# A change to a kernel

A Trainium2 kernel in raw Bass. Each change is traced through the code before it is run; then its result is given, and at the end why.

## The inputs

From the reference program:

~~~python
D_MODEL = 1024
BATCH = 1
SEQ = 256
DEPTH = 2
BRANCH_WIDTH = D_MODEL // 2
N_BRANCH = 3
POOL_WINDOWS = (2, 4, 8, 16)
POOL_GROUPS = len(POOL_WINDOWS)
POOL_WIDTH = BRANCH_WIDTH
POOL_GROUP_DIM = POOL_WIDTH // POOL_GROUPS
DA_HEAD_DIM = 64
DA_WIDTH = BRANCH_WIDTH
DA_HEADS = DA_WIDTH // (2 * DA_HEAD_DIM)
Q_BLOCK = 128
REL_BUCKETS = 32
REL_MAX_DIST = 128
RW_WIDTH = BRANCH_WIDTH
RW_HEAD_DIM = 64
RW_HEADS = RW_WIDTH // RW_HEAD_DIM
DECAY_RANK = 64
ICLR_RANK = 64
GATE_RANK = 128
RW_LOW = 2 * DECAY_RANK + 2 * ICLR_RANK + GATE_RANK
RW_SHIFT_WIDTH = 3 * RW_WIDTH + RW_LOW
RW_SPLITS = [RW_WIDTH, 2 * RW_WIDTH, 3 * RW_WIDTH,
             3 * RW_WIDTH + 2 * DECAY_RANK, 3 * RW_WIDTH + 2 * DECAY_RANK + 2 * ICLR_RANK]
GN_EPS = 64e-5
IN_SPLITS = [POOL_WIDTH, POOL_WIDTH + DA_WIDTH, POOL_WIDTH + 2 * DA_WIDTH,
             POOL_WIDTH + 3 * DA_WIDTH, POOL_WIDTH + 3 * DA_WIDTH + RW_SHIFT_WIDTH]
D_FF = 4 * D_MODEL
LN_EPS = 1e-5
GRID_W = 64
def setup_inputs(seed=0):
    out = dict(first_inputs(seed))
    for name, value in second_inputs(seed + 1).items():
        if name != "x":
            out[name + "_2"] = value
    return out
def setup_inputs(seed=0):
    import zlib
    import numpy as np
    out = dict(_drawn_inputs(seed))
    spreads = {}
    factors = {'ln0_b': 3.689,
     'pool_scale': 8.0,
     'da_lambda': 3.172,
     'da_subln_g': 8.0,
     'rw_w2': 8.0,
     'rw_a0': 8.0,
     'rw_k_k': 8.0,
     'rw_k_a': 8.0,
     'rw_r_k': 2.945,
     'rw_gn_g': 8.0,
     'rw_gn_b': 27.86,
     'b_gate': 8.0,
     'ln1_b': 3.308,
     'ln2_b': 3.36,
     'ada_b_2': 3.361,
     'norm_mix_g_2': 2.691,
     'attn_sinks_2': 64.0,
     'ssm_conv_b_2': 24.165,
     'ssm_D_2': 129.488,
     'ssm_norm_g_2': 3.747,
     'norm_ffn_g_2': 2.74}
    for name, (base, spread) in spreads.items():
        noise = np.random.default_rng([zlib.crc32(name.encode()), seed]).standard_normal(out[name].shape)
        drawn = base * np.exp(spread * noise) if base else spread * noise
        out[name] = __import__('jax').numpy.asarray(drawn.astype(out[name].dtype))
    for name, factor in factors.items():
        out[name] = (out[name] * factor).astype(out[name].dtype)
    return out
~~~

## The kernel

This version passes the check below. Parts that the changes do not touch are left out, as marked.

~~~python
from contextlib import ExitStack
import math
import numpy as np
import concourse.bass as bass
import concourse.mybir as mybir
F32 = mybir.dt.float32
ALU = mybir.AluOpType
ACT = mybir.ActivationFunctionType
AX = mybir.AxisListType
P = 128
T = 256
NT = T // P
D = 1024
KT = D // P
DEPTH = 2
# ... lines 16 to 29 left out
NBANK = 8
HB = 64
C_ID, C_ONE, C_BON, C_MSK, C_LVL, C_SCN, C_POOL, C_IDC, C_SEL = 0, 128, 256, 384, 896, 1664, 2176, 4224, 4288
# ... lines 33 to 44 left out
NF2 = FF2 // P
DI = 2 * D
NG = 8
SH = 32
O_XS, O_B, O_C, O_DT = DI, 2 * DI, 2 * DI + D, 2 * DI + 2 * D
# ... lines 50 to 57 left out
def build(nc, io):
    with ExitStack() as ctx:
        MEM = ctx.enter_context(nc.sbuf_tensor("MEM", [P, 53200], F32))
        PS = ctx.enter_context(nc.psum_tensor("PS", [P, NBANK, 512], F32))
        sems = {}
        def S(name):
            if name not in sems:
                sems[name] = ctx.enter_context(nc.semaphore(name))
            return sems[name]
        cursor = [0]
        def mem(*shape, at=None):
            n = int(np.prod(shape))
            if at is None:
                at = cursor[0]
                cursor[0] += n
            assert at + n <= 53200, (at, n)
            ap = MEM[:, at:at + n]
            if len(shape) == 2:
                ap = ap.rearrange("p (a b) -> p a b", b=shape[1])
            elif len(shape) == 3:
                ap = ap.rearrange("p (a b c) -> p a b c", b=shape[1], c=shape[2])
            elif len(shape) == 4:
                ap = ap.rearrange("p (a b c d) -> p a b c d", b=shape[1], c=shape[2], d=shape[3])
            elif len(shape) == 5:
                ap = ap.rearrange("p (a b c d e) -> p a b c d e", b=shape[1], c=shape[2], d=shape[3], e=shape[4])
            return ap
        RING = mem(NSLOT, SLAB)
        CST = mem(5248)
# ... lines 86 to 142 left out
        R2B = R2A + 2048 + 400 + NPV2
# ... lines 144 to 150 left out
        TKV = mem(6, 64, at=R1 + 4368)
        CTOK = mem(NT, D, at=R2A)
        ROWS2 = mem(2, D, at=R2B + 8446)
        XN = mem(4, D, at=R2B)
        XT2 = mem(KT, 2 * T, at=R2B + 4096)
        QF = mem(8, 2 * T, at=R2B + 8192)
# ... lines 157 to 169 left out
        QS = OA[:, :, 0:P]
        TM2 = mem(2, 512, at=R2B + 32000)
        HID2 = mem(NF2, 2 * T, at=R2B + 8192)
        WSUM = mem(2, 4, 4, P, at=R2B)
        HSUM = mem(3, NF2 // 2, T, at=R2B + 19456)
        XSUM = mem(4, 4, T, at=R2B + 27904)
        E1 = mem(2, T, at=R2B + 32000)
        U2 = mem(T, at=R2B + 32512)
        U3 = mem(T, at=R2B + 32768)
        U4 = mem(T, at=R2B + 33024)
        UPR = mem(4, T, at=R2B + 33280)
        DSUM = mem(2, 4, 2, T, at=R2B)
        D1, D2, D3, D4, DA1, DA2 = [mem(NT, T, at=R2B + 4096 + 512 * i) for i in range(6)]
        NS = mem(2, 4, 2, T, at=R2B)
        N1, N2, N3, N4, NA, NB = [mem(T, at=R2B + 4096 + 256 * i) for i in range(6)]
        XS = mem(4, 2 * T, at=R2B)
        CU = mem(2, 2 * T, at=R2B + 2048)
        W2 = mem(NT, 4, P, at=R2B + 3072)
        XTK = mem(2, 4, T, at=R2B + 8192)
        ZZ = mem(4, T, at=R2B + 10240)
        CV = mem(2, 2, T + 2, at=R2B + 11264)
# ... lines 191 to 219 left out
        ident = CST[:, C_ID:C_ID + P]
# ... lines 221 to 241 left out
        SC = SM[:, 353:369].rearrange("p (k t) -> p k t", k=KT)
# ... lines 243 to 250 left out
        hist, prods = [], {}
        n_read = {"act": 0, "dve": 0}
        eaten = {"act": 0, "dve": 0}
        def filled(eng, by, key):
            n, who, rv = prods[key]
# ... lines 256 to 258 left out
            eng.wait_ge(S("bank_filled"), n + 1)
            return PS[:, n % NBANK, :]
        def peek(eng, key):
            n, who, rv = prods[key]
            eng.wait_ge(S("bank_filled"), n + 1)
            return PS[:, n % NBANK, :]
        def bank_of(key):
            n, by, rv = prods[key]
            return PS[:, n % NBANK, :]
        def emptied(eng, key):
            n, who, rv = prods[key]
            eng.wait_ge(S("bank_read_by_" + who), rv)
        slabs = []
        normed_before = {0: 0, 1: 4, 2: 8, 3: 12, 4: 14}
        STREAMS = {0: (1, 0), 1: (0, 1), 2: (1, 0), 3: (0,), 4: (0,)}
        RMS_TILES = {n: [NT * t + q for t in ts for q in range(NT)] for n, ts in STREAMS.items()}
        tiled_at = {(1, 0): 1, (1, 1): 2, (1, 2): 3, (1, 3): 4, (2, 2): 5, (2, 3): 5, (2, 0): 6, (2, 1): 6, (3, 0): 7, (3, 1): 8, (4, 0): 9, (4, 1): 10}
# ... lines 276 to 282 stand in the diff
        narrow_at = []
        seven_at = []
        SEVENS = [(0, "qk", s) for s in (4, 0, 1, 2, 3)] + [(l, kind, s) for l in range(2) for s in range(NF2 // 2) for kind in ("fg", "fu") if s or kind == "fu"]
        def sevens_of(l, kinds):
            return [i for i, e in enumerate(SEVENS) if e[0] == l and e[1] in kinds]
# ... lines 288 to 291 left out
        def _(pe):
            def take(key, by):
                n = len(hist)
                if n >= NBANK:
                    _, who, rv = prods[hist[n - NBANK]]
                    pe.wait_ge(S("bank_read_by_" + who), rv)
                n_read[by] += 1
                hist.append(key)
                assert key not in prods, key
                prods[key] = (n, by, n_read[by])
                return PS[:, n % NBANK, :]
            def done(ins):
                ins.then_inc(S("bank_filled"), 1)
            def open_slab(src, kt, cols):
                s = len(slabs)
                slabs.append([src, kt, cols, None])
                pe.wait_ge(S(f"slab_loaded{s % NSLOT}"), 16 * (s // NSLOT + 1))
                return RING[:, s % NSLOT, 0:kt * cols].rearrange("p (k n) -> p k n", k=kt)
            def close_slab(after=None):
                slabs[-1][3] = after or ("bank_filled", len(hist))
            def a_slab(w, c0, cols=256):
                return open_slab(w.rearrange("(k p) n -> p k n", p=P)[:, :, c0:c0 + cols], KT, cols)
            def b_slab(w, k0, c0, n=4):
                return open_slab(w[k0 * P:(k0 + n) * P, c0:c0 + 512].rearrange("(k p) n -> p k n", p=P), n, 512)
            def channels(w, c0, cols, keys, by):
                W = a_slab(w, c0, cols)
                for c, key in enumerate(keys):
                    bank = take(key, by[c])
                    for k in range(KT):
                        ins = pe.matmul(bank[:, 0:T], W[:, k, c * P:(c + 1) * P], XT[:, k, :], start=k == 0, stop=k == KT - 1)
                    done(ins)
                close_slab()
# ... lines 324 to 331 left out
            used = [0]
            def wide(w, src, nk, keyf, nt=NT, between=None, second=None, by_token=False, midway=None, turn=None):
                for half in range(2):
                    banks = []
                    for t in range(nt):
                        if half and t and turn is not None:
                            early = turn_banks(turn, 0) if turn != 3 + 2 * DEPTH else normed_banks(0)
                        banks.append(take(keyf(half, t), "dve"))
                    for s, k0 in enumerate(range(0, nk, 4)):
# ... lines 341 to 344 left out
                        last = k0 + n == nk
# ... lines 346 to 364 left out
                        if not last:
                            ins.then_inc(S("slab_used"), 1)
# ... lines 367 to 376 left out
            def turn_normed(n, which=None):
                for t in which or STREAMS[n]:
                    pe.wait_ge(S("rms_normed"), normed_before[n] + NT * (STREAMS[n].index(t) + 1))
                    for c in range(4):
                        bank = take(("nT", n, t, c), ("act", "dve")[c % 2])
                        for k in range(2):
                            for q in range(NT):
                                ins = pe.transpose(bank[:, k * T + q * P:k * T + (q + 1) * P], XN[:, NT * t + q, (2 * c + k) * P:(2 * c + k + 1) * P], ident)
                        done(ins)
                if t == STREAMS[n][-1]:
                    for c in (2, 3):
                        emptied(pe, ("nT", n, t, c))
# ... lines 389 to 395 left out
            def ada_products(n):
                first = n_ada[1]
                n_ada[1] += n
                pe.wait_ge(S("ada_summed"), first + n)
# ... lines 400 to 407 left out
            def ada_turned(n):
                first = n_turned[0]
# ... lines 410 to 417 left out
            def turn_normed_tile(n, t, banks):
                pe.wait_ge(S("rms_normed"), normed_before[3] + t + 1)
# ... lines 420 to 446 left out
            for l in range(DEPTH):
# ... lines 448 to 612 left out
                def scores(g, part):
                    d, c, wave, inst = instances(g)
                    pe.wait_ge(S("rwkv_scaled"), 2 * l + 2)
                    banks = [take((("sl", "sk")[part], l, g, half), "dve") for half in range(2)]
# ... lines 617 to 682 left out
                def right_side(g):
# ... lines 684 to 688 left out
                    banks = [take(("rh", l, g, half), "act") for half in range(2)]
# ... lines 690 to 780 left out
                banks = [take(("up", l, f), "act") for f in range(4)]
# ... lines 782 to 808 left out
            def gate_rows(n, l, which, streams):
                pe.wait_ge(S("mods_ready" if l else "gains_ready"), 1)
                for t in range(streams):
                    for half in range(2):
                        bank = take(("gr", n, t, half), "act")
                        for k in range(4):
                            g = MODF[:, l, t, which, 4 * half + k:4 * half + k + 1].to_broadcast([P, P])
                            ins = pe.matmul(bank[:, k * P:(k + 1) * P], g, ident, start=True, stop=True)
                        done(ins)
            def channels2(w, c0, cols, keys, by, lo=0, hi=2 * T):
                W = a_slab(w, c0, cols)
                for c, key in enumerate(keys):
                    m = min(P, cols - c * P)
                    bank = take(key, by[c])
                    for k in range(KT):
                        ins = pe.matmul(bank[0:m, 0:hi - lo], W[:, k, c * P:c * P + m], XT2[:, k, lo:hi], start=k == 0, stop=k == KT - 1)
                    done(ins)
                close_slab()
            def seven_products(w, c0, l, kind, s):
# ... lines 828 to 830 left out
                W = a_slab(w, c0)
                seven_at.append(len(slabs) - 1)
# ... lines 833 to 837 left out
                lo, hi, m0, m1 = slice(0, 4), slice(4, 8), slice(0, P), slice(P, 2 * P)
                sums = lambda i: WSUM[:, n % 2, i, :, :]
                def product(out, left, right):
                    for k in range(4):
                        ins = pe.matmul(out, left[:, k, :], right[:, k, :], start=k == 0, stop=k == 3)
                    return ins
                product(a[:, x], W[:, lo, m0], XT2[:, lo, x]).then_inc(S("seven_part"), 1)
# ... lines 845 to 851 left out
                done(product(a[:, y], W[:, hi, m0], XT2[:, hi, x]))
                pe.wait_ge(S("u_summed"), 2 * n + 1)
                done(product(c[:, y], W[:, hi, m1], XSUM[:, 3, :, x]))
                pe.wait_ge(S("u_summed"), 2 * n + 2)
                done(product(d[:, y], sums(3), XT2[:, hi, y]))
# ... lines 857 to 895 stand in the diff
                ca, cb = slice(0, T), slice(T, 2 * T)
                for half in range(2):
                    mine = [i for i in range(len(NARROW)) if NARROW[i][0] == half]
                    for group in [[i] for i in mine[:-2]] + [mine[-2:]]:
                        last = len(group) == 2
                        Ws = {}
                        for i in group:
                            _, k0, n = NARROW[i]
                            Ws[i] = b_slab(w, k0, 512 * half, n)
                            narrow_at.append(len(slabs) - 1)
                        if NARROW[group[0]][1] == 0:
                            banks = [take(("n", j, half), "dve" if j else "act") for j in range(6)]
                        pe.wait_ge(S("hid2_done"), NF2 // 2 + (k0 + n) // 2)
                        for name in ("p1", "p6", "p7", "p5", "p4", "p2", "p3") if last else ("p1", "p2", "p3", "p6", "p7", "p5", "p4"):
                            if name == "p6":
                                pe.wait_ge(S("narrow_summed"), group[-1] + 1)
                            lo = T if name == "p7" else 0
                            for i in group:
                                W = Ws[i]
                                for p in range(NARROW[i][2] // 2):
                                    f = NARROW[i][1] // 2 + p
                                    left, right = {
                                        "p1": (HID2[:, 2 * f, x], W[:, 2 * p, ca]),
                                        "p2": (HID2[:, 2 * f + 1, x], W[:, 2 * p + 1, ca]),
                                        "p3": (hs(2, f), W[:, 2 * p + 1, cb]),
                                        "p4": (HID2[:, 2 * f + 1, y], NS[:, (i + 1) % 2, 3, p, :]),
                                        "p5": (hs(0, f), NS[:, (i + 1) % 2, 0, p, :]),
                                        "p6": (hs(1, f), NS[:, (i + 1) % 2, 1, p, :]),
                                        "p7": (HID2[:, 2 * f, y], NS[:, (i + 1) % 2, 2, p, :])}[name]
                                    ins = pe.matmul(banks[NARROW_BANK[name]][:, lo:lo + T], left, right,
                                                    start=f == 0 and name != "p7", stop=f == NF2 // 2 - 1 and name != "p6")
                            if last:
                                if name != "p6":
                                    done(ins)
                            elif name == "p4":
                                ins.then_inc(S("narrow_sums_used"), 1)
                        if last:
                            slabs[-2][3] = ("bank_filled", len(hist))
                            close_slab()
                        else:
                            close_slab(("narrow_sums_used", sum(not e for e in NARROW_LAST[:group[0] + 1])))
            def gate_by_tile(l):
                later = normed_banks(1)
                rows = [take(("gr", 3, 0, half), "act") for half in range(2)]
                W = a_slab(io["ffn_gate"][l], 0)
                banks = [take(("fg", l, c), "act") for c in range(2)]
# ... lines 942 to 960 left out
            def feed_forward_sevens(l):
# ... lines 962 to 968 left out
                for i in FFN7[l]:
                    _, kind, s = SEVENS[i]
# ... lines 971 to 999 left out
            def logits2(h):
# ... lines 1001 to 1005 left out
                for q in range(NT):
                    rows = slice(64 * q, 64 * q + 64)
                    left = QF[rows, c, q * P:(q + 1) * P] if q == h % 2 else QS[rows, c, :]
# ... lines 1009 to 1014 left out
            def turn_p2(h):
                pe.wait_ge(S("p_scaled"), 3 * (h + 1))
                for j in range(2):
                    bank = take(("px", h, j), "act")
                    for k in range(2):
                        for q in range(NT):
                            ins = pe.transpose(bank[:, k * T + q * P:k * T + (q + 1) * P],
                                               PXS[h % 3][:, q, (2 * j + k) * P:(2 * j + k + 1) * P], ident)
                    done(ins)
                bank = take(("pc", h), "act")
                for k in range(2):
                    for q in range(NT):
                        ins = pe.transpose(bank[:, k * T + q * P:k * T + (q + 1) * P], PCS[h % 3][:, q, k * P:(k + 1) * P], ident)
# ... lines 1028 to 1048 left out
            for half in range(2):
                Ws = [b_slab(io["w_o"], 4 * j, 512 * half) for j in range(2)]
                for t in range(4):
                    if half and t == 3:
                        turn_normed(1, (0,))
                    bank = take(("wo2", 0, half, t), "dve")
                    for k in range(KT):
                        ins = pe.matmul(bank, OA[:, k, t * P:(t + 1) * P], Ws[k // 4][:, k % 4, :], start=k == 0, stop=k == KT - 1)
                    done(ins)
# ... lines 1058 to 1067 stand in the diff
                for n, t in enumerate(range(4) if i < 16 else (2, 3)):
                    ins = pe.transpose(bank[:, n * P:(n + 1) * P], XS[:, i % 4, t * P:(t + 1) * P], ident)
                done(ins)
            def projected(W, c, key, hi):
                bank = take(key, "act")
                for k in range(KT):
# ... lines 1074 to 1081 stand in the diff
                    bank = take(("tk",), "act")
                    for n, (src, lo) in enumerate(((CUM, 0), (DT, 0), (WS, 0))):
                        for t in range(NT):
                            ins = pe.transpose(bank[:, (2 * n + t) * 64:(2 * n + t + 1) * 64], src[0:64, lo + t * P:lo + (t + 1) * P], ident[0:64, 0:64])
                    done(ins)
            for i in range(24, 32, 2):
                channels2(w, O_XS + P * i, 256, [("cv", i), ("cv", i + 1)], ("act",) * 2, 0, T)
                if i == 24:
                    turn_conv(22), turn_conv(23)
            def keys_times_queries(g):
                pe.wait_ge(S("conv_done"), CONV.index(24 + g) + 1)
                bank = take(("cb", g), "act")
# ... lines 1094 to 1119 left out
            def mean_square(g, bank):
                pe.wait_ge(S("ys_squared"), g + 1)
                for j in range(2):
                    ins = pe.matmul(bank[:, 0:T], CST[:, C_ONE:C_ONE + P], TM3[:, j, :], start=j == 0, stop=j == 1)
                done(ins)
# ... lines 1125 to 1153 left out
        def _(act):
# ... lines 1155 to 1176 left out
            def squares2(n, tiles=None):
                for t in tiles or RMS_TILES[n]:
                    if n:
                        act.wait_ge(S("x_tiled"), tiled_at[n, t])
                    elif t < NT:
                        act.wait_ge(S("ln_tile_done"), NT * 2 * DEPTH + t + 1)
                    else:
                        act.wait_ge(S("ctx_loaded"), 16)
                    act.activation(XN[:, t, :], tile2(t), ACT.Square, accum_out=MS2[:, t:t + 1]).then_inc(S("tile_squared"), 1)
# ... lines 1186 to 1189 left out
            def modulated(n, which=None):
                l, sh = n // 2, 3 * (n % 2)
                act.wait_ge(S("gains_ready"), n + 1)
                for t in which or STREAMS[n]:
                    for c in (0, 2):
                        b = filled(act, "act", ("nT", n, t, c))
                        for k in range(2):
                            kk = 2 * c + k
                            ins = act.activation(XT2[:, kk, t * T:(t + 1) * T], b[:, k * T:(k + 1) * T], ACT.Identity,
                                                 bias=MODF[:, l, t, sh, kk:kk + 1], scale=GSC[:, t, kk:kk + 1])
                        ins.then_inc(S("bank_read_by_act"), 1)
# ... lines 1201 to 1207 left out
            for l in range(DEPTH):
# ... lines 1209 to 1299 left out
                def gate_work():
                    for n in range(3):
                        for c in range(8):
                            if n:
                                act.wait_ge(S("gated"), 24 * l + 8 * (n - 1) + c + 1)
                            elif c == 0:
                                act.wait_ge(S("x_gained"), NT * (2 * l + 1))
# ... lines 1307 to 1362 left out
                first = 24 * l
# ... lines 1364 to 1371 left out
                if l == DEPTH - 1:
                    act.wait_ge(S("x_gained"), NT * (2 * l + 2))
# ... lines 1374 to 1377 left out
            def p1(i):
# ... lines 1379 to 1384 left out
            def feed_forward_sevens(l):
# ... lines 1386 to 1403 left out
                for i in FFN7[l]:
                    _, kind, s = SEVENS[i]
                    if i < FFN7[l][-1]:
                        p1(i + 1)
                    if kind == "fg":
                        act.wait_ge(S("gate_joined"), (NF2 // 2 - 1) * l + s)
# ... lines 1410 to 1440 left out
            for n in range(7):
                if n < 5:
                    p1(QK7[n])
# ... lines 1444 to 1459 left out
            for i in range(NHQ + 4):
# ... lines 1461 to 1469 left out
                if 2 <= i < NHQ + 2:
                    h = i - 2
                    for j in range(2):
                        if j == 0 and h >= 3:
                            peek(act, ("o2", h - 3))
# ... lines 1475 to 1483 stand in the diff
                b = filled(act, "act", ("cv", CONV[p]))
                st = 1 if CONV[p] >= 24 else 2
                act.activation(CV[:, p % 2, 0:st, 1:T + 1], b[:, 0:st * T].rearrange("p (s n) -> p s n", s=st), ACT.Copy)\
                   .then_inc(S("bank_read_by_act"), 1)
            def conv_out(p):
# ... lines 1489 to 1496 left out
                elif i < 24:
# ... lines 1498 to 1588 left out
            for t in range(NT):
                act.wait_ge(S("out_ready"), t + 1)
                act.dma_start(io["out"][0, t * P:(t + 1) * P, :], XN[:, t, :]).then_inc(S("out_stored"), 16)
            act.wait_ge(S("out_stored"), 16 * NT)
        @block.vector
        def _(dve):
            steps = [0]
            def link(ins):
                steps[0] += 1
                ins.then_inc(S("dve_step"), 1)
                dve.wait_ge(S("dve_step"), steps[0])
            def read(ins):
                ins.then_inc(S("bank_read_by_dve"), 1)
# ... lines 1602 to 1612 left out
            def settle():
                dve.wait_ge(S("bank_read_by_dve"), eaten["dve"])
# ... lines 1615 to 1624 left out
            def gains(n):
                l, sh = n // 2, 3 * (n % 2)
                gain = (W_GM, W_GF)[n % 2] + 8 * l
                for t in range(len(STREAMS[n])):
                    ins = dve.scalar_tensor_tensor(GSC[:, t, :], MODF[:, l, t, sh + 1, :], 1.0, PV2[:, gain:gain + 8], ALU.add, ALU.mult)
                ins.then_inc(S("gains_ready"), 1)
                dve.wait_ge(S("gains_ready"), n + 1)
            def mean_square(n, t):
                dve.wait_ge(S("tile_squared"), normed_before[n] + RMS_TILES[n].index(t) + 1)
                asked[0] += 1
                pow_at[n, t] = asked[0]
                dve.tensor_scalar(MS2[:, t:t + 1], MS2[:, t:t + 1], 1.0 / D, EPS2, ALU.mult, ALU.add).then_inc(S("pow_asked"), 1)
            def rms_scaled(n, t):
                dve.wait_ge(S("pow_done"), pow_at[n, t])
                return dve.tensor_scalar(XN[:, t, :], tile2(t), MS2[:, t:t + 1], None, ALU.mult).then_inc(S("rms_normed"), 1)
            def rms(n):
                for t in RMS_TILES[n]:
                    mean_square(n, t)
                for t in RMS_TILES[n]:
                    rms_scaled(n, t)
            def modulated(n, which=None):
                l, sh = n // 2, 3 * (n % 2)
                for t in which or STREAMS[n]:
                    for c in (1, 3):
                        b = filled(dve, "dve", ("nT", n, t, c))
                        for k in range(2):
                            kk = 2 * c + k
                            ins = dve.tensor_scalar(XT2[:, kk, t * T:(t + 1) * T], b[:, k * T:(k + 1) * T], GSC[:, t, kk:kk + 1],
                                                    MODF[:, l, t, sh, kk:kk + 1], ALU.mult, ALU.add)
                        read(ins)
# ... lines 1655 to 1683 left out
            def ada_outs(n):
                first = n_ada[1]
# ... lines 1686 to 1735 left out
            for l in range(DEPTH):
# ... lines 1737 to 1871 left out
                def scaled(d):
                    emptied(dve, ("icl", l, d, 3))
                    dve.wait_ge(S("decay_exp"), 8 * l + 4 * d + 4)
                    lay = lambda a: a.rearrange("p c (h n) -> p c h n", h=NT)
                    for c in range(4):
                        t = 127 if d == 0 else 0
                        ins = dve.tensor_copy(WC[:, d, c:c + 1], KR[:, d, c, d, 1, t:t + 1])
                    link(ins)
                    dve.tensor_tensor(KR[:, d, :, :, 0, :], KR[:, d, :, :, 0, :], lay(KKT[:, :, :]), ALU.mult)
                    dve.tensor_tensor(KR[:, d, :, :, 1, :], KR[:, d, :, :, 1, :], lay(ZS[:, 0:4, :]), ALU.mult)
                    link(dve.tensor_tensor(TMP[:, :, :], KKT[:, :, :], IC[:, d, :, :], ALU.mult))
                    dve.tensor_tensor(BK[:, d, :, :, 0, :], BK[:, d, :, :, 0, :], lay(TMP[:, :, :]), ALU.mult)
                    for c in range(4):
                        ins = dve.tensor_scalar(IC[:, d, c, :], IC[:, d, c, :], pv(V_KA + c), OKA[:, l, c:c + 1], ALU.mult, ALU.add)
                    link(ins)
                    link(dve.tensor_tensor(IC[:, d, :, :], IC[:, d, :, :], ZS[:, 4:8, :], ALU.mult))
                    dve.tensor_tensor(BK[:, d, :, :, 1, :], BK[:, d, :, :, 1, :], lay(IC[:, d, :, :]), ALU.mult).then_inc(S("rwkv_scaled"), 1)
# ... lines 1889 to 1972 left out
                dve.wait_ge(S("x_gained"), NT * (2 * l + 1))
# ... lines 1974 to 1991 left out
                dve.wait_ge(S("x_gained"), NT * (2 * l + 2))
# ... lines 1993 to 2028 left out
            def residual2(name, l, tiles, n):
                if n < 3:
                    gains(n + 1)
                for half in range(2):
                    for t in range(tiles):
# ... lines 2034 to 2043 left out
                        if half:
                            ins.then_inc(S("x_tiled"), 1)
# ... lines 2046 to 2049 left out
                            if n == 3:
                                dve.wait_ge(S("rms_normed"), normed_before[4] + t + 1)
                                dve.wait_ge(S("gain_loaded"), 16)
                                dve.tensor_tensor(XN[:, t, :], XN[:, t, :], GR[:, 1, :], ALU.mult).then_inc(S("out_ready"), 1)
# ... lines 2054 to 2094 left out
            def feed_forward_sevens(l):
# ... lines 2096 to 2105 left out
                for i in FFN7[l]:
                    _, kind, s = SEVENS[i]
# ... lines 2108 to 2111 left out
                    if up:
                        h4 = h.rearrange("p a (b n) -> p a b n", b=2)
                        if s:
                            dve.wait_ge(S("gate_silu"), (NF2 // 2 - 1) * l + s)
# ... lines 2116 to 2118 left out
                        dve.wait_ge(S("hid2_multiplied"), NF2 // 2 * l + s + 1)
# ... lines 2120 to 2126 left out
                        dve.tensor_tensor(s4, a12, s2, ALU.subtract).then_inc(S("hid2_done"), 1)
# ... lines 2128 to 2133 left out
            def narrow_weights(i):
                half, k0, m = NARROW[i]
                at = narrow_at[i]
                dve.wait_ge(S(f"slab_loaded{at % NSLOT}"), 16 * (at // NSLOT + 1))
                if i >= 2:
                    if NARROW_LAST[i - 2]:
                        peek(dve, ("n", 3, NARROW[i - 2][0]))
                    else:
                        dve.wait_ge(S("narrow_sums_used"), sum(not e for e in NARROW_LAST[:i - 1]))
# ... lines 2143 to 2149 left out
            def narrow_joined(n):
# ... lines 2151 to 2153 left out
                def ended(t):
                    rms_scaled(n + 1, t)
                    dve.wait_ge(S("rms_normed"), normed_before[4] + t + 1)
                    dve.wait_ge(S("gain_loaded"), 16)
                    dve.tensor_tensor(XN[:, t, :], XN[:, t, :], GR[:, 1, :], ALU.mult).then_inc(S("out_ready"), 1)
                narrow_weights(1)
                for i, (half, k0, m) in enumerate(NARROW):
                    if k0 + m == NF2:
                        ca, cb = slice(512 * half, 512 * half + T), slice(512 * half + T, 512 * half + 2 * T)
# ... lines 2163 to 2166 left out
                        settle()
# ... lines 2168 to 2171 left out
                        gated(NA, 0, cb)
                        b = filled(dve, "dve", ("n", 3, half))
                        read(dve.tensor_tensor(NB, b[:, 0:T], N3, ALU.add))
                        settle()
                        ins = gated(NB, 0, ca)
                        if half:
                            ins.then_inc(S("x_tiled"), 1)
# ... lines 2179 to 2183 left out
                        settle()
                        link(gated(NA, 1, ca))
                        if half:
                            mean_square(n + 1, 0)
                        b = filled(dve, "dve", ("n", 5, half))
                        read(dve.tensor_tensor(NB, b[:, 0:T], N4, ALU.add))
                        settle()
                        ins = gated(NB, 1, cb)
                        if half:
                            ins.then_inc(S("x_tiled"), 1)
                            ended(0)
                            mean_square(n + 1, 1)
                            ended(1)
                        else:
                            link(ins)
                    elif i + 2 < len(NARROW) and NARROW[i + 2][0] == half:
                        narrow_weights(i + 2)
            def down_weights(i):
                half, k0, m = DOWN7[i]
# ... lines 2203 to 2212 stand in the diff
                dve.tensor_tensor(q(2), b22, b12, ALU.subtract)
                link(dve.tensor_tensor(q(0), b12, b11, ALU.subtract))
                link(dve.tensor_tensor(q(1), b22, q(0), ALU.subtract))
                dve.tensor_tensor(q(3), b21, q(1), ALU.subtract).then_inc(S("down_summed"), 1)
            def down_joined(n):
                def scaled(c, stream, cols):
                    return dve.tensor_tensor(c, c, GR[:, stream, cols].unsqueeze(1).to_broadcast([P, NT, T]), ALU.mult)
                def added(c, stream, cols):
                    x = (XTOK, CTOK)[stream][:, :, cols]
                    return dve.tensor_tensor(x, x, c, ALU.add)
                bank = lambda name, half: filled(dve, "dve", (name, half)).rearrange("p (t n) -> p t n", t=NT)
                down_weights(1)
                for i, (half, k0, m) in enumerate(DOWN7):
                    if k0 + m == NF2:
                        ca, cb = slice(512 * half, 512 * half + T), slice(512 * half + T, 512 * half + 2 * T)
# ... lines 2228 to 2257 stand in the diff
                        if half:
# ... lines 2259 to 2265 stand in the diff
            x_sums(T)
            weights(0)
            def roped(s):
                for c in range(2 * s, 2 * s + 2):
# ... lines 2270 to 2273 left out
                    settle()
# ... lines 2275 to 2307 left out
            for i in range(NHQ + 1):
                if i < NHQ:
                    maxes2(i)
                if 1 <= i <= NHQ:
# ... lines 2312 to 2320 stand in the diff
            dve.nop().then_inc(S("dt_in"), 1)
            dve.memset(CV[:, :, :, 0:1], 0.0)
            link(dve.memset(CV[:, :, :, T + 1:T + 2], 0.0))
            dve.wait_ge(S("dt_step"), 4)
            link(dve.scalar_tensor_tensor(DT[0:64, :], DT[0:64, :], 0.0, WS[0:64, :], ALU.max, ALU.add))
            link(dve.tensor_scalar(DA[0:64, :], DT[0:64, :], EXA[0:64, :], -1.0, ALU.mult, ALU.mult))
            for lo in (0, T):
                for d in range(2):
                    o = CUM[32 * d:32 * d + 32, lo:lo + T]
                    i = DA[32 * d:32 * d + 32, lo:lo + T]
# ... lines 2331 to 2338 left out
            def conv(p):
                i = CONV[p]
                emptied(dve, ("cv", i))
# ... lines 2342 to 2360 left out
            def args(g, j):
                f, bk = slice(4 * g, 4 * g + 4), slice(SH + 4 * g, SH + 4 * g + 4)
                cf = TKV[:, j, f].unsqueeze(2).to_broadcast([P, 4, P])
                cb = TKV[:, j, bk].unsqueeze(2).to_broadcast([P, 4, P])
# ... lines 2365 to 2440 left out
        def _(pool):
            def rows(n):
                for j in range(2):
                    pool.dma_start((ROWS2 if n == 2 * DEPTH else ROWS)[:, j, :], io["ln_rows"][n, j].partition_broadcast(P)).then_inc(S("rows_loaded"), 16)
# ... lines 2445 to 2457 left out
            rows(0)
# ... lines 2459 to 2464 left out
            def gained(n):
                pool.wait_ge(S("rows_loaded"), 32 * (n + 1))
                for t in range(NT):
# ... lines 2468 to 2472 left out
                    pool.tensor_tensor(x, x, ROWS[:, 1, :], ALU.add).then_inc(S("x_gained"), 1)
            pool.wait_ge(S("tables_loaded"), 16)
            gained(0)
            for l in range(DEPTH):
                for h in range(NH1):
                    power(RMS[:, NT * h:NT * h + NT])
                for pair in range(4):
                    for m in range(1, LEVELS):
                        for g in (2 * pair, 2 * pair + 1):
# ... lines 2482 to 2484 left out
                            elif m > 2:
                                emptied(pool, ("Z", l, g, m - 2))
                            ins = pool.tensor_tensor(UM[i2][:, m % 2, :, :], UT[i2][:, :, :],
                                                     LVL[:, d, m, :].unsqueeze(1).to_broadcast([P, 4, HB]), ALU.mult)
                            ins.then_inc(S("level_masked"), 1)
                pool.wait_ge(S("merged"), l + 1)
                rows(2 * l + 1)
# ... lines 2492 to 2502 stand in the diff
                    pool.dma_start(CTOK[:, :, :], io["ctx"].rearrange("b (t p) d -> p (b t) d", p=P)).then_inc(S("ctx_loaded"), 16)
                    for t in RMS_TILES[0][:NT]:
                        power(MS2[:, t:t + 1])
                for t in range(NT):
# ... lines 2507 to 2509 left out
            for n in range(3):
                for t in RMS_TILES[n][0 if n else NT:]:
# ... lines 2512 to 2549 left out
            for s in range(NF2 // 2):
                pool.wait_ge(S("hid2_multiplied"), NF2 // 2 + s + 1)
# ... lines 2552 to 2558 left out
                pool.tensor_tensor(s4, a12, s2, ALU.subtract).then_inc(S("hid2_done"), 1)
# ... lines 2560 to 2562 left out
        def _(sp):
# ... lines 2564 to 2571 left out
def constants():
# ... lines 2573 to 2591 left out
    for g, win in enumerate(POOL_WINDOWS):
        left = win // 2
        right = win - 1 - left
        for tt in range(T):
            lo, hi = max(tt - left, 0), min(tt + right + 1, T)
# ... lines 2597 to 2624 left out
def kernel(**inputs):
# ... lines 2626 to 2636 left out
    rows = [(a["ln0_g"], a["ln0_b"])]
# ... lines 2638 to 2661 left out
    io = {k: nc.dram_tensor(k, v.shape, F32, kind="ExternalInput").ap() for k, v in arrays.items()}
    io["bias_dram"] = nc.dram_tensor("bias_dram", (NH1, 512), F32, kind="Internal").ap()
    io["cum_dram"] = nc.dram_tensor("cum_dram", (64, T), F32, kind="Internal").ap()
    io["ecf_dram"] = nc.dram_tensor("ecf_dram", (64, T), F32, kind="Internal").ap()
    io["out"] = nc.dram_tensor("out", (1, T, D), F32, kind="ExternalOutput").ap()
# ... lines 2667 to 2669 left out
~~~

## The check

Each version is built for the chip and then run in the instruction-level simulator with its race detector on. The run must end, and the outputs must be finite and agree with the reference within bounds. A version can fail by a data race, a semaphore race, a deadlock, NaN or inf, wrong values, a read of memory that it has not written, or a refusal by the build. The simulator fills memory that was never written with NaN and refuses most reads of bytes that still belong to an earlier tile.

## Change 1, to the kernel above

~~~diff
--- before.py
+++ after.py
@@ -276,7 +276,8 @@
         ada_at = {}
         down_at = []
         DOWN7 = [(half, max(0, k0), 4 if k0 > 0 else 2) for half in range(2) for k0 in range(-2, NF2, 4)]
-        DOWN_BANKS = ("p1", "p6", "p2", "p7", "p5", "p4", "p3")
+        DOWN_LAST = [k0 + n >= NF2 - 4 for _, k0, n in DOWN7]
+        DOWN_BANKS = ("p1", "p6", "p7", "p5", "p4", "p2", "p3")
         NARROW = [(half, max(0, k0), 4 if k0 > 0 else 2) for half in range(2) for k0 in range(-2, NF2, 4)]
         NARROW_LAST = [k0 + n > NF2 - 8 and k0 + n <= NF2 for _, k0, n in NARROW]
         NARROW_BANK = {"p1": 0, "p6": 1, "p7": 1, "p5": 2, "p4": 3, "p2": 4, "p3": 5}
@@ -857,39 +858,47 @@
                 close_slab()
             def down_sevens(w):
                 x, y = slice(0, T), slice(T, 2 * T)
-                for i, (half, k0, n) in enumerate(DOWN7):
-                    last = k0 + n == NF2
-                    W = b_slab(w, k0, 512 * half, n)
-                    down_at.append(len(slabs) - 1)
-                    if k0 == 0:
-                        banks = {name: take((name, half), "act" if name == "p1" else "dve") for name in DOWN_BANKS}
-                    pe.wait_ge(S("hid2_done"), (k0 + n) // 2)
-                    for name in DOWN_BANKS:
-                        if name == "p6":
-                            pe.wait_ge(S("down_summed"), i + 1)
-                        for t in range(NT):
-                            for p in range(n // 2):
-                                f = k0 // 2 + p
-                                left, right = {
-                                    "p1": (HID2[:, 2 * f, x], W[:, 2 * p, x]),
-                                    "p2": (HID2[:, 2 * f + 1, x], W[:, 2 * p + 1, x]),
-                                    "p3": (HSUM[:, 2, f, :], W[:, 2 * p + 1, y]),
-                                    "p4": (HID2[:, 2 * f + 1, y], DSUM[:, i % 2, 3, p, :]),
-                                    "p5": (HSUM[:, 0, f, :], DSUM[:, i % 2, 0, p, :]),
-                                    "p6": (HSUM[:, 1, f, :], DSUM[:, i % 2, 1, p, :]),
-                                    "p7": (HID2[:, 2 * f, y], DSUM[:, i % 2, 2, p, :])}[name]
-                                ins = pe.matmul(banks[name][:, t * T:(t + 1) * T], left[:, t * P:(t + 1) * P], right,
-                                                start=f == 0 and t == 0, stop=f == NF2 // 2 - 1 and t == NT - 1)
+                for half in range(2):
+                    mine = [i for i in range(len(DOWN7)) if DOWN7[i][0] == half]
+                    for group in [[i] for i in mine[:-2]] + [mine[-2:]]:
+                        last = len(group) == 2
+                        Ws = {}
+                        for i in group:
+                            _, k0, n = DOWN7[i]
+                            Ws[i] = b_slab(w, k0, 512 * half, n)
+                            down_at.append(len(slabs) - 1)
+                        if DOWN7[group[0]][1] == 0:
+                            banks = {name: take((name, half), "act" if name == "p1" else "dve") for name in DOWN_BANKS}
+                        pe.wait_ge(S("hid2_done"), (k0 + n) // 2)
+                        for name in DOWN_BANKS:
+                            if name == "p6":
+                                pe.wait_ge(S("down_summed"), group[-1] + 1)
+                            for t in range(NT):
+                                for i in group:
+                                    W = Ws[i]
+                                    for p in range(DOWN7[i][2] // 2):
+                                        f = DOWN7[i][1] // 2 + p
+                                        left, right = {
+                                            "p1": (HID2[:, 2 * f, x], W[:, 2 * p, x]),
+                                            "p2": (HID2[:, 2 * f + 1, x], W[:, 2 * p + 1, x]),
+                                            "p3": (HSUM[:, 2, f, :], W[:, 2 * p + 1, y]),
+                                            "p4": (HID2[:, 2 * f + 1, y], DSUM[:, i % 2, 3, p, :]),
+                                            "p5": (HSUM[:, 0, f, :], DSUM[:, i % 2, 0, p, :]),
+                                            "p6": (HSUM[:, 1, f, :], DSUM[:, i % 2, 1, p, :]),
+                                            "p7": (HID2[:, 2 * f, y], DSUM[:, i % 2, 2, p, :])}[name]
+                                        ins = pe.matmul(banks[name][:, t * T:(t + 1) * T], left[:, t * P:(t + 1) * P], right,
+                                                        start=f == 0 and t == 0, stop=f == NF2 // 2 - 1 and t == NT - 1)
+                            if last:
+                                done(ins)
+                            elif name == "p4":
+                                ins.then_inc(S("down_sums_used"), 1)
                         if last:
-                            done(ins)
-                        elif name == "p4":
-                            ins.then_inc(S("down_sums_used"), 1)
-                    if last:
-                        close_slab()
-                    else:
-                        ins.then_inc(S("slab_used"), 1)
-                        used[0] += 1
-                        close_slab(("slab_used", used[0]))
+                            slabs[-2][3] = ("bank_filled", len(hist))
+                            close_slab()
+                        else:
+                            ins.then_inc(S("slab_used"), 1)
+                            used[0] += 1
+                            close_slab(("slab_used", used[0]))
             def down_narrow(w):
                 x, y = slice(P, 2 * P), slice(0, P)
                 hs = lambda j, f: HID2[:, 2 * f + j // 2, T + P * (j % 2):T + P * (j % 2) + P]
@@ -1058,10 +1067,37 @@
                 slabs[-2][3] = ("bank_filled", len(hist))
                 close_slab()
             feed_forward_sevens(0)
+            w = io["ssm_w_in"]
+            turn_normed(2, (1,))
             gate_rows(2, 1, 2, 1)
-            turn_normed(2)
-            w = io["ssm_w_in"]
-            channels2(w, O_DT, 64, [("dt",)], ("dve",))
+            early = [take(("nT", 2, 0, c), ("act", "dve")[c % 2]) for c in range(4)]
+            dt_bank = take(("dt",), "dve")
+            W16 = a_slab(w, O_XS + P * 16, 256)
+            Wdt = a_slab(w, O_DT, 64)
+            first = [take(("cv", 16 + c), "act") for c in range(2)]
+            def first_part(c, lo, hi):
+                for k in range(KT):
+                    ins = pe.matmul(first[c][:, lo:hi], W16[:, k, c * P:(c + 1) * P], XT2[:, k, lo:hi], start=k == 0, stop=k == KT - 1)
+                return ins
+            for c in (2, 3):
+                emptied(pe, ("nT", 2, 1, c))
+            for c in range(2):
+                first_part(c, T, 2 * T)
+            pe.wait_ge(S("rms_normed"), normed_before[2] + 2 * NT)
+            for c, bank in enumerate(early):
+                for k in range(2):
+                    for q in range(NT):
+                        ins = pe.transpose(bank[:, k * T + q * P:k * T + (q + 1) * P], XN[:, q, (2 * c + k) * P:(2 * c + k + 1) * P], ident)
+                done(ins)
+            for c in (2, 3):
+                emptied(pe, ("nT", 2, 0, c))
+            for k in range(KT):
+                ins = pe.matmul(dt_bank[0:64, :], Wdt[:, k, :], XT2[:, k, :], start=k == 0, stop=k == KT - 1)
+            done(ins)
+            close_slab(("bank_filled", prods["dt",][0] + 1))
+            for c in range(2):
+                done(first_part(c, 0, T))
+            slabs[-2][3] = ("bank_filled", len(hist))
             def turn_conv(i):
                 pe.wait_ge(S("conv_done"), CONV.index(i) + 1)
                 bank = take(("ct", i), "dve")
@@ -1074,8 +1110,8 @@
                     ins = pe.matmul(bank[:, 0:hi], W[:, k, c * P:(c + 1) * P], XT2[:, k, 0:hi], start=k == 0, stop=k == KT - 1)
                 done(ins)
             for i in range(16, 24, 2):
-                channels2(w, O_XS + P * i, 256, [("cv", i), ("cv", i + 1)], ("act",) * 2)
                 if i >= 18:
+                    channels2(w, O_XS + P * i, 256, [("cv", i), ("cv", i + 1)], ("act",) * 2)
                     turn_conv(i - 2), turn_conv(i - 1)
                 if i == 20:
                     pe.wait_ge(S("dt_ready"), 1)
@@ -1475,9 +1511,11 @@
                         copy(("px", h, j), PXTS[h % 3][:, 2 * j:2 * j + 2, :].rearrange("p a b -> p (a b)"))
                     copy(("pc", h), PCTS[h % 3].rearrange("p a b -> p (a b)"))
             feed_forward_sevens(0)
-            squares2(2)
+            squares2(2, (2, 3))
+            modulated(2, (1,))
+            squares2(2, (0, 1))
             gate_rows(2, 1)
-            modulated(2)
+            modulated(2, (0,))
             def conv_in(p):
                 if p >= 2:
                     act.wait_ge(S("conv_summed"), p - 1)
@@ -2203,10 +2241,10 @@
                 at = down_at[i]
                 dve.wait_ge(S(f"slab_loaded{at % NSLOT}"), 16 * (at // NSLOT + 1))
                 if i >= 2:
-                    if DOWN7[i - 2][1] + DOWN7[i - 2][2] == NF2:
+                    if DOWN_LAST[i - 2]:
                         peek(dve, ("p4", DOWN7[i - 2][0]))
                     else:
-                        dve.wait_ge(S("down_sums_used"), sum(a + b < NF2 for _, a, b in DOWN7[:i - 1]))
+                        dve.wait_ge(S("down_sums_used"), sum(not e for e in DOWN_LAST[:i - 1]))
                 W = RING[:, at % NSLOT, 0:512 * m].rearrange("p (k n) -> p k n", k=m)
                 b11, b12, b21, b22 = [W[:, j:m:2, c:c + T] for j in range(2) for c in (0, T)]
                 q = lambda j: DSUM[:, i % 2, j, 0:m // 2, :]
@@ -2228,30 +2266,41 @@
                         b = bank("p6", half)
                         emptied(dve, ("p1", half))
                         read(dve.tensor_tensor(D2, b, D1, ALU.add))
-                        b = bank("p2", half)
-                        read(dve.tensor_tensor(DA1, b, D1, ALU.add))
+                        settle()
+                        b = bank("p7", half)
+                        read(dve.tensor_tensor(D3, b, D2, ALU.add))
                         settle()
                         emptied(dve, ("gr", n, 1, 1))
-                        link(scaled(DA1, 0, ca))
-                        b = bank("p7", half)
-                        read(dve.tensor_tensor(D3, b, D2, ALU.add))
-                        added(DA1, 0, ca)
-                        settle()
                         b = bank("p5", half)
                         dve.tensor_tensor(DA2, b, D3, ALU.add)
                         read(dve.tensor_tensor(D4, b, D2, ALU.add))
                         settle()
                         link(scaled(DA2, 1, cb))
+                        link(added(DA2, 1, cb))
                         b = bank("p4", half)
-                        link(added(DA2, 1, cb))
                         read(dve.tensor_tensor(DA1, b, D3, ALU.add))
                         settle()
                         link(scaled(DA1, 1, ca))
-                        b = bank("p3", half)
-                        read(dve.tensor_tensor(DA2, b, D4, ALU.add))
                         ins = added(DA1, 1, ca)
                         if half:
                             ins.then_inc(S("x_tiled"), 1)
+                            gains(n + 1)
+                            for t in RMS_TILES[n + 1][:NT]:
+                                mean_square(n + 1, t)
+                        else:
+                            link(ins)
+                            for j in range(i + 1, i + 3):
+                                down_weights(j)
+                        b = bank("p2", half)
+                        read(dve.tensor_tensor(DA1, b, D1, ALU.add))
+                        settle()
+                        link(scaled(DA1, 0, ca))
+                        ins = added(DA1, 0, ca)
+                        if half:
+                            for t in RMS_TILES[n + 1][:NT]:
+                                rms_scaled(n + 1, t)
+                        b = bank("p3", half)
+                        read(dve.tensor_tensor(DA2, b, D4, ALU.add))
                         settle()
                         link(scaled(DA2, 0, cb))
                         ins = added(DA2, 0, cb)
@@ -2259,7 +2308,7 @@
                             ins.then_inc(S("x_tiled"), 1)
                         else:
                             link(ins)
-                    if i + 2 < len(DOWN7):
+                    elif i + 2 < len(DOWN7) and DOWN7[i + 2][0] == half:
                         down_weights(i + 2)
             modulated(0, (0,))
             emptied(dve, ("nT", 0, 0, 2))
@@ -2312,9 +2361,12 @@
                     combine2(i - 1)
             residual2("wo2", 0, 4, 0)
             feed_forward_sevens(0)
-            gains(2)
-            rms(2)
-            modulated(2)
+            modulated(2, (1,))
+            for t in RMS_TILES[2][NT:]:
+                mean_square(2, t)
+            for t in RMS_TILES[2][NT:]:
+                rms_scaled(2, t)
+            modulated(2, (0,))
             b = filled(dve, "dve", ("dt",))
             read(dve.tensor_scalar(DT[0:64, :], b[0:64, :], PV2[0:64, W_DTB:W_DTB + 1], None, ALU.add))
             settle()
@@ -2492,11 +2544,11 @@
                 for t in range(NT):
                     power(RSD[:, t:t + 1])
                 gained(2 * l + 1)
+                pool.wait_ge(S("x_gained"), NT * (2 * l + 2))
+                rows(2 * l + 2)
                 for f in range(DFF // P):
                     emptied(pool, ("up", l, f))
                     pool.tensor_tensor(HID[:, f, :], HID[:, f, :], HID[:, f, :], ALU.mult).then_inc(S("hid_squared"), 1)
-                pool.wait_ge(S("x_gained"), NT * (2 * l + 2))
-                rows(2 * l + 2)
                 if l < DEPTH - 1:
                     lora(l + 1)
                 else:
~~~

### Trace

1. Hunks in order.
   - Setup: adds `DOWN_LAST` and reorders `DOWN_BANKS` to p1, p6, p7, p5, p4, p2, p3.
   - PE `down_sevens`: groups the last two slabs of each half; touches `down_sums_used`, `slab_used`, `down_summed`.
   - PE start of the second block: turns stream 1, then gate rows, then stream 0; takes `early`, `dt_bank` and `first` by hand; slabs `W16`, `Wdt`.
   - PE loop 16 to 22: skips `channels2` at i = 16.
   - ACT: `squares2` and `modulated` split by stream.
   - DVE `down_weights`, `down_joined`: new wait counts, new order over D1..DA2; `gains`, `mean_square`, `rms_scaled` move inside.
   - DVE main: tail shortened to stream 1 modulation, then stream 0.
   - Pool: `rows(2 * l + 2)` and its wait move ahead of the squaring loop.

2. Slab counts. `HSUM` spans R2B+19456 to R2B+27904, 8448 words, and is 3 × (NF2 // 2) × 256, so NF2 // 2 = 11 and NF2 = 22. `DOWN7` per half is k0 = 0 (n=2), then 2, 6, 10, 14, 18 (n=4): six entries, indices 0 to 11. `k0 + n >= 18` marks 4, 5, 10, 11, exactly each final group.

3. `down_weights`. Before i = 5 the wait is `sum(not e for e in DOWN_LAST[:4])` = 4, and groups 0 to 3 give four increments. i = 6 and 7 peek p4 of half 0, which the trip has already consumed. i = 9 waits for `DOWN_LAST[:8]` = 6, given by 0-3, 6, 7. At i = 4 the new `elif` finds `DOWN7[6][0]` = 1 and skips; i = 5 calls 6 and 7. Each entry is summed once, in order, so `down_summed` ≥ `group[-1] + 1` can be met. The ring depth is not printed.

4. Bank order. PE completes p1, p6, p7, p5, p4, p2, p3, and DVE reads p6, p7, p5, p4, p2, p3. Take order and read order agree, so the `rv` values hold. For the second block, number the takes from 0: nT stream 1 are 0-3, gr 4-5, early 6-9, dt 10, cv16/cv17 11-12. `done` runs in the same order. ACT reads 0, 2, 4, 5, 6, 8, 11, 12; DVE reads 1, 3, 7, 9, 10. Both match.

5. Could `first` deadlock? Take 12 needs take 4, gr half 0, read by ACT. ACT reaches `gate_rows` after `squares2(2, (0, 1))`, which needs `x_tiled` 6 from the end of `down_joined`; that needs no later PE work. The waits form no cycle.

6. Accumulation in `first`. Columns 256-511 are finished before the start on columns 0-255 clears the bank's bits. The Trainium skill's PSUM page says such a clear touches bits, not data, so the finished half survives.

7. `DSUM` against `XN`. Both start at R2B: `DSUM[:, 1]` is words 2048-4095, which is `XN` tiles 2 and 3. ACT `squares2(2, (2, 3))` writes there after `x_tiled` 5. That increment sits on `added(DA1, 1, ca)` in half 1, after DVE consumed p4. The products that read DSUM are p6, p7, p5, p4, all ahead of that point on PE. Closed by the new bank order.

8. `XT2` against the down temporaries. `XT2 = mem(KT, 2 * T, at=R2B + 4096)`: block kk covers R2B+4096+512·kk, with stream 1 in its upper 256 words. `D1 ... DA2` are at `R2B + 4096 + 512 * i`: DA1 is block 4 and DA2 is block 5. So `XT2[:, 5, 256:512]` is exactly `DA2[:, 1, :]`. The old ACT code ran `squares2(2)` over all four tiles, and so passed `x_tiled` 6, before modulating. Does anything still hold stream 1's modulation back until DA2 is dead?

9. DVE, half 1, after the p2 work:
   - `rms_scaled(n + 1, t)` for tiles 2 and 3 raises `rms_normed` to 10;
   - `read(dve.tensor_tensor(DA2, b, D4, ALU.add))`, then `link(scaled(DA2, 0, cb))`, then `added(DA2, 0, cb)` raising `x_tiled` to 6.
   The normalised tiles are thus released before DA2 is written, scaled and added.

10. PE: `turn_normed(2, (1,))` waits for `rms_normed` ≥ 8 + 2 = 10 and takes four banks. Each take looks eight back: c = 0 finds p3 of half 0, c = 1 finds p1, c = 2 finds p6, c = 3 finds p7 of half 1. All of these are read before the p3 read. So c = 2 can be filled while DVE is still at p3.

11. ACT: `squares2(2, (2, 3))` waits for `x_tiled` 5. Then `modulated(2, (1,))` waits for `gains_ready` 3, raised before p2, and for `filled(act, "act", ("nT", 2, 1, 2))`. With c = 2, k = 1, kk = 5 it writes `XT2[:, 5, 256:512]`. Its first wait for `x_tiled` 6 is in `squares2(2, (0, 1))`, after that write. No printed wait orders ACT's write against DVE's write and two uses of `DA2[:, 1, :]`.

12. Is the race perhaps closed through p3 itself? PE issues p3 before the transposes, but that only orders the matmul, not DVE's reading of p3. `settle` makes DVE wait on itself. The page on the chip's architecture in the Trainium skill says engines run in parallel and meet only through semaphores, so the pair stays open. Left-out lines of ACT's and PE's `feed_forward_sevens` precede both streams and cannot be read here.

13. DVE's own `modulated(2, (1,))` writes kk = 2, 3, 6, 7, that is D3, D4 and beyond DA2, later in its queue; the earlier reads are settled or linked except the last `added`, which reads DA2 only. No second fault.

14. Pool hunk. `rows(2 * l + 2)` follows `x_gained` ≥ `NT * (2 * l + 2)`, so `gained` has finished with `ROWS`. For l = 1 it targets `ROWS2` at R2B+8446; what else is live there is in left-out lines.

15. `gains(2)` now runs in the middle of `down_joined`, reading `MODF[:, 1]`; its producers are left out. `GSC` of n = 1 is long consumed.

16. Weighing: counts, bank order and `XN` reuse close. The `DA2` overlap with stream 1's early modulation does not: it is an unordered pair of accesses to the same SBUF words, which the race detector should report whichever engine arrives first. Wrong values are only a possible consequence on some timings. The forecast is a data race.

Verdict before the run: it fails with a data race (chance of passing: 7 in 100).

### Result

The version failed with a data race.

~~~text
RaceCondition: Single-core race (core 0)
WRITE(MEM) without proper synchronization with prior op READ(MEM) which is DVE instruction #1933, but this WRITE is only synchronized with DVE instructions through #1930.
Prior Instruction I-17067 : DVE TensorTensor wait:S[dve_step]>=480 out=[dt.float32@MEM_set+14208:[[53200, 128], [1024, 2], [1, 256]]] in=[dt.float32@MEM_set+14208:[[53200, 128], [1024, 2], [1, 256]], dt.float32@MEM_set+24914:[[53200, 128], [1, 512]]] op=AluOpType.add  update:S[x_tiled]++1
Current Instruction I-12666 : ACT Activation out=[dt.float32@MEM_set+25170:[[53200, 128], [1, 256]]] in=[dt.float32@PS_set+3840:[[4096, 128], [1, 256]], dt.float32@MEM_set+17846:[[53200, 128], [1, 1]], dt.float32@MEM_set+12181:[[53200, 128], [1, 1]], 0] func=ActivationFunctionType.Identity  update:S[bank_read_by_act]++1
~~~

## Trying a fix

Step 11 found it: I-12666 is ACT's kk=5 write at 25170, inside `DA2` at 24914; I-17067, DVE #1933, is the last `added`. `rms_normed` covers only #1930. ACT needs `x_tiled` 6 first; waiting there keeps the split order.

~~~diff
--- before.py
+++ after.py
@@ -1513,4 +1513,5 @@
             feed_forward_sevens(0)
             squares2(2, (2, 3))
+            act.wait_ge(S("x_tiled"), tiled_at[2, 0])
             modulated(2, (1,))
             squares2(2, (0, 1))
~~~

`x_tiled` reaches 6 on the last `added` itself, so every ACT write of stream 1 into `XT2` follows all uses of `DA2`. The p3 product precedes the transposes on PE, and DVE reaches that increment with no need of ACT's modulation, so no cycle appears. The remaining risk is a second fault in the hand-ordered takes or slabs of the next block; the counts checked leave it small. Chance of passing: 86 in 100.

The patched version passed the check.

The pass confirms that ACT's wait for `x_tiled` 6 orders its stream 1 writes after `DA2`'s last use; the patched version was not run on a chip. It cures the race and keeps the hunks, none of them tested alone. It gives up the overlap of ACT's stream 1 modulation with the p3 tail, even for kk 0, 1 and 4. Using `D3` for the p3 sum, with DVE waiting for the last `added` before its own modulation of stream 1, looks possible; that was not run.

## Why change 1 failed

The rule comes from the Trainium skill: engines run in parallel, and unsynchronised access to one memory is a real hazard. Before the change, `DA2` was protected: ACT's `squares2(2)` passed `x_tiled` 6 before any modulation, and DVE's `gains(2)` and `rms(2)` followed the whole join. On a chip, wrong sums or a wrong `XT2` are possible; not run.

The trace in hindsight. The forecast of a data race was right. Step 8 found the overlap and steps 9 to 11 showed that nothing printed orders it.

Steps 12, 14 and 15 touch left-out lines. The patched version adds a single ACT wait and leaves the hunks in place, so its pass shows that the simulator accepts together the new counts, the bank order, the split accumulation, the early `gains(2)` and the moved `rows`.

To carry over. When a stage, or a part of it, is started earlier, compare the addresses it writes with the previous stage's temporaries, and check that a wait ahead of those writes covers the temporaries' last use.
